# A change to a kernel

A Trainium2 kernel in Tile for eight cores. Each change is traced through the code before it is run; then its result is given, and at the end why.

## The inputs

From the reference program:

~~~python
D_MODEL = 1024
BATCH = 1
SEQ = 1024
DEPTH = 1
CHUNK = 64
D_MIX = D_MODEL
A_HEADS = 8
A_HEAD_DIM = 64
A_WIDTH = A_HEADS * A_HEAD_DIM
IDX_HEADS = 8
IDX_DIM = 32
TOPK_MAX = 256
B_HEADS = 4
B_KEY_DIM = 64
B_VAL_DIM = 128
B_WIDTH = B_HEADS * B_VAL_DIM
B_KEY_WIDTH = B_HEADS * B_KEY_DIM
GATE_RANK = 16
GATE_NORMALIZER = 16.0
N_BUCKETS = 32
MAX_DISTANCE = 128
D_FF = ((8 * D_MODEL + 3 * 256 - 1) // (3 * 256)) * 256
EPS = 1e-6
NEG = -1e30
SPLIT_SIZES = (
    A_WIDTH, A_WIDTH, A_WIDTH,
    IDX_HEADS * IDX_DIM, IDX_DIM, IDX_HEADS,
    B_KEY_WIDTH, B_KEY_WIDTH, B_WIDTH,
    GATE_RANK, B_WIDTH,
)
D_IN = sum(SPLIT_SIZES)
kernel_name = "hymba_dsa_gla_streaming_block"
_drawn_inputs = setup_float32
def setup_float32(seed: int = 0) -> dict:
    key = jax.random.key(0)
    ks = jax.random.split(key, 16)
    f32 = jnp.float32
    nrm = lambda k, shape, s: jax.random.normal(k, shape, f32) * s
    return {
        "x": nrm(ks[0], (BATCH, SEQ, D_MODEL), 1.0),
        "norm_mix": 1.0 + nrm(ks[1], (DEPTH, D_MODEL), 0.02),
        "w_in": nrm(ks[2], (DEPTH, D_MODEL, D_IN), D_MODEL ** -0.5),
        "w_gate_up": nrm(ks[3], (DEPTH, GATE_RANK, B_KEY_WIDTH), GATE_RANK ** -0.5),
        "b_gate": nrm(ks[4], (DEPTH, B_KEY_WIDTH), 0.01),
        "gla_norm": 1.0 + nrm(ks[5], (DEPTH, B_WIDTH), 0.02),
        "w_out": nrm(ks[6], (DEPTH, D_MIX, D_MODEL), D_MIX ** -0.5),
        "rel_bias": nrm(ks[7], (N_BUCKETS, A_HEADS), 0.2),
        "norm_ffn": 1.0 + nrm(ks[8], (DEPTH, D_MODEL), 0.02),
        "w_ffn_gate": nrm(ks[9], (DEPTH, D_MODEL, D_FF), D_MODEL ** -0.5),
        "w_ffn_up": nrm(ks[10], (DEPTH, D_MODEL, D_FF), D_MODEL ** -0.5),
        "w_ffn_down": nrm(ks[11], (DEPTH, D_FF, D_MODEL), D_FF ** -0.5),
        "norm_final": 1.0 + nrm(ks[12], (D_MODEL,), 0.02),
    }
def setup_float32(seed=0):
    import zlib
    import numpy as np
    out = dict(_drawn_inputs(seed))
    spreads = {}
    factors = {'b_gate': 8.0, 'gla_norm': 6.463, 'rel_bias': 4.689, 'norm_ffn': 4.352, 'norm_final': 2.89}
    for name, (base, spread) in spreads.items():
        noise = np.random.default_rng([zlib.crc32(name.encode()), seed]).standard_normal(out[name].shape)
        drawn = base * np.exp(spread * noise) if base else spread * noise
        out[name] = __import__('jax').numpy.asarray(drawn.astype(out[name].dtype))
    for name, factor in factors.items():
        out[name] = (out[name] * factor).astype(out[name].dtype)
    return out
def setup_inputs():
    return {k: jnp.asarray(v).astype(jnp.bfloat16) for k, v in setup_float32(0).items()}
~~~

## The kernel

This version passes the check below. Parts that the changes do not touch are left out, as marked.

~~~python
import math
from contextlib import ExitStack
import ml_dtypes
import numpy as np
import concourse.bass as bass
import concourse.tile as tile
from concourse import mybir
from concourse.libnrt import PhysicalAddress, get_dma_mask_from_physical, logical_to_physical_core_id
F32 = mybir.dt.float32
BF = mybir.dt.bfloat16
AF = mybir.ActivationFunctionType
ALU = mybir.AluOpType
AX = mybir.AxisListType
PSUM = bass.MemoryType.PSUM
NEG = -1e30
GROUP = [list(range(8))]
EPS = 1e-6
C_QA, C_KA, C_VA, C_QI, C_KI, C_WI, C_QB, C_KB, C_VB, C_GD, C_OG, C_END = (
    0, 512, 1024, 1536, 1792, 1824, 1832, 2088, 2344, 2856, 2872, 3384)
def input_shard_spec():
    return {"x": (None, ("core_a", "core_b", "hbm"), None)}
def _bucket(rel):
    n = np.abs(rel)
    nf = np.maximum(n, 1).astype(np.float32)
    large = 8 + (np.log(nf / np.float32(8)) / np.float32(math.log(16)) * np.float32(8)).astype(np.int32)
    return np.where(rel > 0, 16, 0) + np.where(n < 8, n, np.minimum(large, 15))
NR = 7
# ... lines 28 to 56 left out
def kernel(tc, ins, outs):
# ... lines 58 to 61 left out
    fl_d = nc.inline_tensor(fl_np, name="fl_const")
    w_in = ins["w_in"]
    V, S, G, T, SP = nc.vector, nc.scalar, nc.gpsimd, nc.tensor, nc.sync
    with ExitStack() as es:
        pool = es.enter_context(tc.tile_pool(name="p", bufs=1))
        wk2 = es.enter_context(tc.tile_pool(name="wk2", bufs=2))
        big = es.enter_context(tc.tile_pool(name="big", bufs=1))
        psa = es.enter_context(tc.tile_pool(name="psa", bufs=2, space=PSUM))
        psb = es.enter_context(tc.tile_pool(name="psb", bufs=4, space=PSUM))
        dram = es.enter_context(tc.tile_pool(name="dr", bufs=1, space=bass.MemoryType.DRAM))
        E_ = mybir.EngineType
        es.enter_context(tc.manual_schedule(engines={E_.PE, E_.Activation, E_.DVE, E_.Pool, E_.SP}))
        def sb(shape, dt, name):
            return pool.tile(shape, dt, name=name)
        def pa(name="pa"):
            return psa.tile([128, 1024], F32, name=name, tag="pa")
        def pb(name="pb"):
            return psb.tile([128, 512], F32, name=name, tag="pb")
        def pt(name="pt"):
            return psb.tile([128, 512], F32, name=name, tag="pb")[:].bitcast(BF).rearrange("p (k r) -> p k r", k=8)
        done = []
        def after(later, earlier):
            tc.add_manual_dep(later.ins, earlier.ins.name, mybir.DependencyInfo(mybir.DependencyClass.Sync, mybir.DependencyReason.DATA), reason="load order")
# ... lines 85 to 90 left out
        def rt(reg, shape, dt, name, at=None):
            n = 1
            for d in shape[1:]:
                n *= d
            nbytes = (n * (4 if dt == F32 else 2) + 31) // 32 * 32
            if at is not None:
                return big.tile(shape, dt, name=name, offset=at)
            t_ = big.tile(shape, dt, name=name, offset=cur[reg])
            cur[reg] += nbytes
            assert cur[reg] <= lim[reg], (reg, name, cur[reg] - lim[reg])
            return t_
        def load(out, in_, lag=4):
            d_ = SP.dma_start(out=out, in_=in_)
            if len(done) >= lag:
                after(d_, done[-lag])
            done.append(d_)
            return d_
        def small(out, in_):
            return SP.dma_start(out=out, in_=in_)
        woff = [A0]
        def win(c0, c1, name):
            n = c1 - c0
            t_ = big.tile([128, 8, n], BF, name=name, offset=woff[0])
            woff[0] += (8 * n * 2 + 31) // 32 * 32
            return t_, w_in[0, :, c0:c1].rearrange("(k p) c -> p k c", p=128)
        wz = sb([128, 512], BF, "wz")
        V.memset(wz[:].bitcast(F32), 0.0)
        def keep_hot(n, dst, dep=None):
            for i in range(n):
                m_ = T.matmul(dst, lhsT=wz[:, 0:128], rhs=wz[:], start=True, stop=True)
                if dep is not None and i == 0:
                    after(m_, dep)
        hot0 = pb("hot0")
        pid_t = T.partition_id()
        keep_hot(3, hot0[:])
        warm = sb([1, 2], F32, "warm")
        V.memset(warm[:, 0:1], 1.0)
        S.activation(out=warm[:, 1:2], in_=warm[:, 0:1], func=AF.Softplus)
        ident = sb([128, 128], BF, "ident")
        small(ident[:], id_d[:, 0:128])
        xt = sb([128, 1024], BF, "xt")
        small(xt[:], ins["x"][0, :, :])
        g8 = sb([8, 128], BF, "g8")
        small(g8[:], ins["norm_mix"][0, :].rearrange("(k p) -> k p", k=8))
        w_idx, src = win(C_QI, C_QB, "w_idx")
        small(w_idx[:], src)
        gx = sb([8, 128], BF, "gx")
        small(gx[0:8, :], ins["norm_ffn"][0, :].rearrange("(k p) -> k p", k=8))
        w_gd, src = win(C_GD, C_OG, "w_gd")
        small(w_gd[:], src)
        w_b, src_b = win(C_QB, C_VB, "w_b")
        load(w_b[:, 0:4, :], src_b[:, 0:4, :])
        nrow = sb([1, 1024], BF, "nrow")
        small(nrow[:], ins["norm_final"][:].unsqueeze(0))
        nlb = sb([128, 1024], BF, "nlb")
        wgu = sb([16, 256], BF, "wgu")
        small(wgu[:], ins["w_gate_up"][0, :, :])
        bgt = sb([1, 256], BF, "bgt")
        small(bgt[:], ins["b_gate"][0:1, :])
        oht = rt("B", [32, 384], BF, "oht")
        small(oht[:], oh_d[:, :])
        rbt = sb([32, 8], BF, "rbt")
        small(rbt[:], ins["rel_bias"][:, :])
        flip_ = sb([128, 128], BF, "flip_")
        small(flip_[:], id_d[:, 128:256])
        vmt = rt("E", [128, 1024], F32, "vmt")
        cft = sb([128, 385], F32, "cft")
        flt = sb([128, 88], F32, "flt")
        SP.dma_start(out=flt[:], in_=fl_d[bass.ds(SP.partition_id(), 1), :, :].rearrange("o p c -> (o p) c"))
        c16 = sb([128, 128], F32, "c16")
        def tables():
            G.iota(vmt[:], pattern=[[1, 1024]], base=0, channel_multiplier=0, allow_small_or_imprecise_dtypes=True)
            G.tensor_scalar(out=vmt[:], in0=vmt[:], scalar1=-2.0 ** -60, scalar2=None, op0=ALU.mult)
            G.tensor_tensor(out=vmt[:].rearrange("p (j c) -> p j c", j=8), in0=vmt[:].rearrange("p (j c) -> p j c", j=8), in1=flt[:, 68:76].unsqueeze(2).to_broadcast([128, 8, 128]), op=ALU.add)
            G.memset(vmt[0:64, 960:1024], NEG)
            G.memset(c16[:], -1.0 / 16)
            G.memset(cft[:, 384:385], -1.0 / 16)
            G.affine_select(out=cft[:, 0:128], in_=c16[:], pattern=[[1, 128]], base=0, channel_multiplier=-1, compare_op=ALU.is_ge, fill=0.0)
            G.affine_select(out=cft[:, 256:384], in_=c16[:], pattern=[[-1, 128]], base=-1, channel_multiplier=1, compare_op=ALU.is_ge, fill=0.0)
            G.tensor_copy(out=cft[:, 128:256], in_=cft[:, 0:128])
            G.tensor_scalar(out=cft[0:64, 128:256], in0=cft[0:64, 0:128], scalar1=1.0 / 16, scalar2=None, op0=ALU.add)
        kbuf = rt("C", [128, 15, 4, 128], BF, "kbuf")
        VB0 = cur["C"]
        vbuf = rt("C", [128, 15, 512], BF, "vbuf")
        kib = rt("C", [128, 15, 128], BF, "kib")
        nb = rt("D", [128, 8, 256], BF, "nb")
        D1 = cur["D"]
        qz = rt("E", [128, 8, 128], BF, "qz")
        gz = rt("C", [128, 3, 2, 128], BF, "gz")
        epsn = sb([128, 2], F32, "epsn")
        V.memset(epsn[:, 0:1], -0.5)
        V.memset(epsn[:, 1:2], 0.5)
        onesf = sb([128, 128], F32, "onesf")
        V.memset(onesf[:], 1.0)
# ... lines 185 to 190 left out
        G.memset(vbuf[:, 0:7, :].bitcast(F32), 0.0)
        def rstd_of(ss, n, name, eng=V, mul=1.0):
            r_ = sb(list(ss.shape), F32, name + "_r")
            eng.tensor_scalar(out=r_[:], in0=ss, scalar1=n * EPS, scalar2=mul, op0=ALU.add, op1=ALU.mult)
            G.tensor_tensor(out=r_[:], in0=r_[:], in1=epsn[:, 0:1].to_broadcast(list(ss.shape)), op=ALU.pow)
            return r_
# ... lines 197 to 199 left out
        for k in range(8):
            T.transpose(p1[k // 4][:, k % 4, :], xt[:, k * 128:(k + 1) * 128], ident[:])
        sq = rt("B", [128, 1024], BF, "sq")
        ss0 = sb([128, 1], F32, "ss0")
        scr = sb([128, 1024], BF, "scr")
        S.activation(out=sq[:], in_=xt[:], func=AF.Square, accum_out=ss0[:])
        gT = sb([128, 8], F32, "gT")
        V.tensor_copy(out=gT[:], in_=pgT[:, 0:8])
        xT = rt("B", [128, 8, 128], BF, "xT")
        def scale_g(q):
            V.tensor_tensor(out=xT[:, 4 * q:4 * q + 4, :], in0=p1[q][:, 0:4, :], in1=gT[:, 4 * q:4 * q + 4].unsqueeze(2).to_broadcast([128, 4, 128]), op=ALU.mult)
        scale_g(0)
        r0 = rstd_of(ss0[:], 1024, "r0")
        scale_g(1)
        dg = sb([128, 128], F32, "dg")
        V.tensor_scalar(out=dg[:], in0=ident[:], scalar1=r0[:, 0:1], scalar2=32.0, op0=ALU.mult, op1=ALU.mult)
        V.tensor_scalar(out=r0[:], in0=r0[:], scalar1=32.0, scalar2=None, op0=ALU.mult)
        hot0 = pb("hot0")
        keep_hot(2, hot0[:])
        pk = pb()
        for k in range(8):
            for c in range(4):
                T.matmul(pk[32 * c:32 * c + 32, 0:128], lhsT=w_idx[:, k, 256:288], rhs=xT[:, k, :], start=(k == 0), stop=(k == 7), tile_position=(0, 32 * c))
        prb = pb()
        T.matmul(prb[:, 0:128], lhsT=onesf[:], rhs=dg[:], start=True, stop=True)
        rb = sb([128, 128], F32, "rb")
        S.copy(out=rb[:], in_=prb[:, 0:128])
        kis = rt("B", [128, 128], BF, "kis")
        V.tensor_tensor(out=kis[:], in0=pk[:, 0:128], in1=rb[:], op=ALU.mult)
        dmy = sb([128, 4], F32, "dmy")
        S.copy(out=dmy[:, 0:1], in_=kis[:, 0:1])
        S.copy(out=dmy[:, 1:2], in_=dmy[:, 0:1])
        gate2 = S.copy(out=dmy[:, 2:3], in_=dmy[:, 1:2])
        after(load(w_b[:, 4:8, :], src_b[:, 4:8, :]), gate2)
        w_vb, src = win(C_VB, C_GD, "w_vb")
        for kk in (0, 4):
            load(w_vb[:, kk:kk + 4, :], src[:, kk:kk + 4, :])
        with tc.collective(replica_groups=GROUP, shared_outs=[kib[:, 7:15, :]], sems=1) as cc:
            (rs,) = cc.sems
            cc.remote_dma_broadcast_einops(kib[:, 7:15, :], kis[:], remote_sem=rs, repeat="R p f -> S p R f")
            hT = rt("B", [128, 8, 128], BF, "hT")
            G.tensor_tensor(out=hT[:], in0=xT[:], in1=rb[:].unsqueeze(1).to_broadcast([128, 8, 128]), op=ALU.mult)
            pq = pa()
            for t in range(2):
                for k in range(8):
                    T.matmul(pq[:, t * 128:(t + 1) * 128], lhsT=w_idx[:, k, t * 128:(t + 1) * 128], rhs=xT[:, k, :], start=(k == 0), stop=(k == 7))
            for k in range(8):
                T.matmul(pq[:, 256:264], lhsT=xT[:, k, :], rhs=w_idx[:, k, 288:296], start=(k == 0), stop=(k == 7))
            T.transpose(pgT[:, 8:16], gx[:], ident[0:8, 0:8])
            gxT = sb([128, 8], F32, "gxT")
            S.copy(out=gxT[:], in_=pgT[:, 8:16])
            tables()
            pgd = pb()
            for k in range(8):
                T.matmul(pgd[0:16, 0:128], lhsT=w_gd[:, k, :], rhs=xT[:, k, :], start=(k == 0), stop=(k == 7))
            pn = pb()
            T.matmul(pn[0:8, 0:384], lhsT=rbt[:], rhs=oht[:], start=True, stop=True)
            nbs = sb([8, 384], BF, "nbs")
            S.copy(out=nbs[:], in_=pn[0:8, 0:384])
            qT = rt("B", [128, 2, 128], BF, "qT")
            qT2 = rt("B", [128, 2, 128], BF, "qT2")
# ... lines 261 to 264 left out
            pz = pb()
            T.matmul(pz[:, 0:256], lhsT=gd[:], rhs=wgu[:], start=True, stop=False)
            T.matmul(pz[:, 0:256], lhsT=ones2[0:1, :], rhs=bgt[:], start=False, stop=True)
            sp = rt("B", [128, 256], F32, "sp")
            V.tensor_copy(out=qT2[:, :, 64:128], in_=qT[:, :, 64:128])
# ... lines 270 to 273 left out
            for h in range(4, 8):
                S.activation(out=dw[:, h, :], in_=ident[:], func=AF.Copy, scale=wi[:, 0, h // 4, h % 4:h % 4 + 1])
            S.activation(out=sp[:], in_=pz[:, 0:256], func=AF.Softplus, scale=-1.0)
            nbd = dram.tile([8, 384], BF, name="nbd")
            SP.dma_start(out=nbd[:], in_=nbs[:])
            w_k, src = win(C_KA, C_VA, "w_k")
            for kk in (0, 4):
                load(w_k[:, kk:kk + 4, :], src[:, kk:kk + 4, :])
            nbv = nbd[:]
            skew = bass.AP(nbv.tensor, nbv.offset, [[1, 128], [384, 8], [1, 256]])
            SP.dma_start(out=nb[:], in_=skew)
            w_v, src = win(C_VA, C_QI, "w_v")
            for kk in (0, 4):
                load(w_v[:, kk:kk + 4, :], src[:, kk:kk + 4, :])
            w_q, src = win(C_QA, C_KA, "w_q")
            for kk in (0, 4):
                load(w_q[:, kk:kk + 4, :], src[:, kk:kk + 4, :])
            w_og, src = win(C_OG, C_END, "w_og")
            for kk in (0, 4):
                load(w_og[:, kk:kk + 4, :], src[:, kk:kk + 4, :])
            glg = sb([128, 512], BF, "glg")
            load(glg[:], ins["gla_norm"][0, :].partition_broadcast(128))
            cc.wait_inc(rs, 16, acquire=[kib[:, 7:15, :]])
        kwin = rt("B", [128, 8, 128], BF, "kwin")
        V.tensor_copy(out=kwin[:], in_=kib[:, bass.ds(pid_v, 8), :])
        for h in range(4):
            V.tensor_scalar(out=dw[:, h, :], in0=ident[:], scalar1=wi[:, 0, h // 4, h % 4:h % 4 + 1], scalar2=None, op0=ALU.mult)
        hot0 = pb("hot0")
        keep_hot(2, hot0[:])
        x_ = [pb("x_"), pb("x_")]
        units = [(c, t, j) for c in range(2) for t in range(2) for j in range(4)]
        rls = [None] * 16
        rsum = sb([128, 16], F32, "rsum")
        rsw = sb([128, 16], F32, "rsw")
        def qk_pair(u):
            if u % 6 == 4:
                dst = [pb("pd")[:], pb("pd")[:]]
                if u == 4:
                    keep_hot(1, dst[0])
            else:
                d2 = pa("pd")
                dst = [d2[:, 0:512], d2[:, 512:1024]]
            for i in range(2):
                c, t, j = units[u + i]
                js = slice(32 * j, 32 * j + 32)
                kw = kwin[js, c * 4:c * 4 + 4, :].rearrange("p s k -> p (s k)")
                d_ = dst[i]
                if c == 0:
                    T.matmul(d_, lhsT=qT[js, t, :], rhs=kw, start=True, stop=True, tile_position=(32 * j, 0))
                else:
                    T.matmul(d_[:, 0:448], lhsT=qT[js, t, :], rhs=kw[:, 0:448], start=True, stop=True, tile_position=(32 * j, 0))
                    T.matmul(d_[:, 448:512], lhsT=qT2[js, t, :], rhs=kw[:, 448:512], start=True, stop=True, tile_position=(32 * j, 0))
            for i in range(2):
                rls[u + i] = rt("D", [128, 512], BF, f"rl{u + i}", at=D1 + ((u + i) % 8) * 1024)
                if (u % 6, i) in ((0, 0), (0, 1), (4, 0)):
                    S.activation(out=rls[u + i][:], in_=dst[i], func=AF.Relu, accum_out=rsum[:, u + i:u + i + 1])
                else:
                    V.tensor_scalar(out=rls[u + i][:], in0=dst[i], scalar1=0.0, scalar2=None, op0=ALU.max, op1=ALU.add, accum_out=rsum[:, u + i:u + i + 1])
        def add_unit(u):
            c, t, j = units[u]
            T.matmul(x_[c][:], lhsT=dw[:, 4 * t + j, :], rhs=rls[u][:], start=(t == 0 and j == 0), stop=(t == 1 and j == 3))
        ed = rt("B", [128, 256], F32, "ed")
        eb = rt("B", [128, 256], F32, "eb")
        ec = rt("B", [128, 256], F32, "ec")
        en = rt("B", [128, 256], F32, "en")
        dc = sb([128, 2], F32, "dc")
        qk_pair(0)
        qk_pair(2)
        qk_pair(4)
        for q, a_ in ([], [0, 2]), ([6], [1, 3]), ([8, 10], [4, 5, 6, 7]), ([12, 14], range(8, 16)):
            for u in q:
                qk_pair(u)
            for u in a_:
                add_unit(u)
        s12 = sb([128, 4], F32, "s12")
        jv = rt("D", [128, 1024], BF, "jv", at=D1 + 8320)
        ja = rt("D", [128, 1024], BF, "ja", at=D1 + 10368)
        xs = vmt
        me = sb([128, 2], F32, "me")
        mm = sb([128, 2], F32, "mm")
        def stats(c):
            S.activation(out=ja[:, c * 512:(c + 1) * 512], in_=x_[c][:], func=AF.Square, accum_out=s12[:, 2 + c:3 + c])
        def to_sbuf(c):
            cs = slice(c * 512, (c + 1) * 512)
            V.tensor_tensor(out=xs[:, cs], in0=x_[c][:], in1=vmt[:, cs], op=ALU.add)
        stats(0)
        to_sbuf(0)
        V.tensor_tensor_reduce(out=rsw[:], in0=rsum[:], in1=wi[:].rearrange("p c t j -> p (c t j)"), op0=ALU.mult, op1=ALU.add, scale=1.0, scalar=0.0, accum_out=s12[:, 0:1])
        stats(1)
        sg_ = sb([128, 1], F32, "sg_")
        wrr = sb([128, 3 * NR + 1, 2], F32, "wrr")
        wr = wrr[:, 0:NR + 1, :]
        ws = wrr[:, NR + 1:2 * NR + 1, :]
        wd = wrr[:, 2 * NR + 1:3 * NR + 1, :]
        tb = sb([128, 2], F32, "tb")
        pa_ = sb([128, 1], F32, "pa_")
        pb_ = sb([128, 1], F32, "pb_")
        cA = sb([128, 1], F32, "cA")
        cB = sb([128, 1], F32, "cB")
        S.activation(out=dmy[:, 3:4], in_=dmy[:, 2:3], func=AF.Exp, scale=0.0)
        V.tensor_tensor(out=me[:, 0:1], in0=s12[:, 0:1], in1=flt[:, 8:9], op=ALU.mult)
        V.tensor_tensor(out=sg_[:], in0=me[:, 0:1], in1=me[:, 0:1], op=ALU.mult)
        V.tensor_scalar(out=mm[:], in0=flt[:, 16:18], scalar1=me[:, 0:1], scalar2=None, op0=ALU.mult)
        V.scalar_tensor_tensor(out=me[:, 1:2], in0=s12[:, 2:3], scalar=s12[:, 3:4], in1=flt[:, 9:10], op0=ALU.add, op1=ALU.mult)
        V.tensor_scalar(out=sg_[:], in0=me[:, 1:2], scalar1=sg_[:, 0:1], scalar2=0.0, op0=ALU.subtract, op1=ALU.max)
        G.tensor_tensor(out=sg_[:], in0=sg_[:], in1=epsn[:, 1:2], op=ALU.pow)
        to_sbuf(1)
        V.scalar_tensor_tensor(out=tb[:], in0=flt[:, 13:15], scalar=sg_[:, 0:1], in1=mm[:], op0=ALU.mult, op1=ALU.add)
        V.tensor_scalar(out=wrr[:].rearrange("p n c -> p (n c)"), in0=flt[:, 24:24 + 2 * (3 * NR + 1)], scalar1=sg_[:, 0:1], scalar2=None, op0=ALU.mult)
        pc = pa("pc")
        T.matmul(pc[:, 0:256], lhsT=cft[:, 256:384], rhs=sp[:], start=True, stop=True)
        for t in range(2):
            T.matmul(pc[:, 768 + t:769 + t], lhsT=sp[:, t * 128:(t + 1) * 128], rhs=cft[:, 384:385], start=True, stop=True)
        T.matmul(pc[:, 256:512], lhsT=cft[:, 0:128], rhs=sp[:], start=True, stop=True)
        T.matmul(pc[:, 512:768], lhsT=cft[:, 128:256], rhs=sp[:], start=True, stop=True)
        def proj(w, n, out):
            for k in range(8):
                T.matmul(out, lhsT=hT[:, k, :], rhs=w[:, k, 0:n], start=(k == 0), stop=(k == 7))
        def projT(w, out):
            for t in range(4):
                for k in range(8):
                    T.matmul(out[:, t * 128:(t + 1) * 128], lhsT=w[:, k, t * 128:(t + 1) * 128], rhs=hT[:, k, :], start=(k == 0), stop=(k == 7))
        def h_pre():
            st_["qk"], st_["vb"] = pb(), pb()
            proj(w_b, 512, st_["qk"][:])
            proj(w_vb, 512, st_["vb"][:])
        def h0():
            S.activation(out=ed[:], in_=pc[:, 0:256], func=AF.Exp)
            S.activation(out=dc[:], in_=pc[:, 768:770], func=AF.Exp)
            S.activation(out=eb[:], in_=pc[:, 256:512], func=AF.Exp)
            G.tensor_copy(out=sts[:, 256:258], in_=dc[:])
            G.tensor_tensor(out=sts[:, 258:260], in0=dc[:], in1=sts[:, 256:258], op=ALU.subtract)
            st_["k"] = pb()
            projT(w_k, st_["k"])
        def h1():
            S.copy(out=kb[:], in_=st_["qk"][:, 256:512])
            S.mul(out=qb[:], in_=st_["qk"][:, 0:256], mul=0.125)
            S.activation(out=ec[:], in_=pc[:, 512:768], func=AF.Exp)
            G.tensor_tensor(out=kd[:], in0=kb[:], in1=ed[:], op=ALU.mult)
            G.tensor_tensor(out=g4[:, 0, :], in0=qb[:], in1=eb[:], op=ALU.mult)
        def h2():
            S.copy(out=vb[:], in_=st_["vb"][:])
            G.tensor_tensor(out=g4[:, 1, :], in0=qb[:], in1=ec[:], op=ALU.mult)
            pS = pb()
            st_["S"] = pS
            for h in range(4):
                T.matmul(pS[(h % 2) * 64:(h % 2) * 64 + 64, (h // 2) * 128:(h // 2) * 128 + 128], lhsT=kd[:, h * 64:(h + 1) * 64], rhs=vb[:, h * 128:(h + 1) * 128], start=True, stop=True)
            st_["v"] = pb()
            proj(w_v, 512, st_["v"][:])
        def h3():
            S.copy(out=sts[:, 0:256], in_=st_["S"][:, 0:256])
            S.copy(out=ks[:], in_=st_["k"][:].rearrange("p (t r) -> p t r", t=4))
            st_["q"] = pb()
            projT(w_q, st_["q"])
        def q_half(half):
            S.mul(out=qz[:].rearrange("p (t e) r -> p t e r", e=2)[half * 64:(half + 1) * 64, :, half, :],
                  in_=st_["q"][half * 64:(half + 1) * 64, :].rearrange("p (t r) -> p t r", t=4), mul=0.125)
        def h4():
            st_["vs"] = S.copy(out=vs[:], in_=st_["v"][:])
            S.activation(out=en[:], in_=pc[:, 512:768], func=AF.Exp, scale=-1.0)
            st_["og"] = pb()
            proj(w_og, 512, st_["og"][:])
        def h5():
            q_half(0)
            q_half(1)
            p5 = pt()
            st_["p5"] = p5
            for a in range(3):
                for t in range(2):
                    T.transpose(p5[:, a * 2 + t, :], g4[:, a, t * 128:(t + 1) * 128], ident[:])
        def h6():
            S.copy(out=gz[:], in_=st_["p5"][:, 0:6, :].rearrange("p (a t) r -> p a t r", a=3))
        def h_end():
            st_["att"] = pa()
            for h in range(4):
                o_ = (h % 2) * 512 + (h // 2) * 128
                e = slice((h % 2) * 64, (h % 2) * 64 + 64)
                T.matmul(st_["att"][:, o_:o_ + 128], lhsT=gz[e, 2, h // 2, :], rhs=gz[e, 1, h // 2, :], start=True, stop=True, tile_position=((h % 2) * 64, 0))
            S.copy(out=att0[:].rearrange("p (t e) r -> p t e r", e=2), in_=st_["att"][:].rearrange("p (e x) -> p e x", e=2)[:, :, 0:256].rearrange("p e (t r) -> p t e r", t=2))
        st_ = {}
        qb = rt("B", [128, 256], F32, "qb")
# ... lines 455 to 467 left out
        def probe(i):
            st_["probe"] = V.tensor_scalar(out=jv[:], in0=xs[:], scalar1=tb[:, 0:1], scalar2=None, op0=ALU.is_ge, op1=ALU.add, accum_out=cA[:])
            S.activation(out=ja[:], in_=xs[:], func=AF.Sign, bias=tb[:, 1:2], accum_out=cB[:])
        base = [sb([128, 2], F32, f"base{i}") for i in range(2)]
        def rounds(i, hook):
            probe(i)
            V.tensor_tensor(out=base[i % 2][:], in0=tb[:], in1=wd[:, i, :], op=ALU.add)
            if hook:
                hook()
            if i == 5:
                keep_hot(4, hot2[:, 0:512], st_["probe"])
            V.tensor_scalar(out=pa_[:], in0=cB[:], scalar1=-512.5, scalar2=None, op0=ALU.is_ge)
            V.scalar_tensor_tensor(out=pb_[:], in0=cA[:], scalar=255.5, in1=pa_[:], op0=ALU.is_ge, op1=ALU.add)
            V.scalar_tensor_tensor(out=tb[:], in0=ws[:, i, :], scalar=pb_[:, 0:1], in1=base[i % 2][:], op0=ALU.mult, op1=ALU.add)
        hot2 = pa("hot2")
        h_pre()
        KV = [kbuf[:, 7:15, :, :], vbuf[:, 7:15, :]]
# ... lines 485 to 492 left out
        with tc.collective(replica_groups=GROUP, shared_outs=KV + [str_[:]], sems=2) as cc:
# ... lines 494 to 502 left out
            d0 = dm[:, 0, 0:7, :]
            G.tensor_scalar(out=d0, in0=str_[:, 1:8, 256:258], scalar1=-1.0, scalar2=None, op0=ALU.add)
            G.tensor_tensor(out=d0, in0=d0, in1=str_[:, 1:8, 258:260], op=ALU.add)
            G.tensor_tensor(out=d0, in0=d0, in1=flt[:, 1:8].unsqueeze(2).to_broadcast([128, 7, 2]), op=ALU.mult)
            G.tensor_scalar(out=d0, in0=d0, scalar1=1.0, scalar2=None, op0=ALU.add)
            G.tensor_tensor(out=dm[:, 1, 0:7, :], in0=dm[:, 0, 0:7, :], in1=dm[:, 0, 1:8, :], op=ALU.mult)
            G.tensor_tensor(out=dm[:, 2, 0:7, :], in0=dm[:, 1, 0:7, :], in1=dm[:, 1, 2:9, :], op=ALU.mult)
            G.tensor_tensor(out=dm[:, 0, 0:7, :], in0=dm[:, 2, 0:7, :], in1=dm[:, 2, 4:11, :], op=ALU.mult)
            G.tensor_tensor(out=cj[:], in0=dm[:, 0, 0:7, :], in1=flt[:, 0:7].unsqueeze(2).to_broadcast([128, 7, 2]), op=ALU.mult)
            G.affine_select(out=dcj[:], in_=cj[:].rearrange("p j t -> p (j t)").unsqueeze(2).to_broadcast([128, 14, 128]), pattern=[[0, 14], [1, 128]], base=0, channel_multiplier=-1, compare_op=ALU.is_equal, fill=0.0)
            cc.wait_inc(rkv, inc, acquire=KV)
            rounds(5, h5)
            rounds(6, h6)
        cur["A"] = A0
        w_o = rt("A", [128, 8, 1024], BF, "w_o")
        src = ins["w_out"][0, :, :].rearrange("(k p) c -> p k c", p=128)
        for kk in range(0, 8, 2):
            d_ = load(w_o[:, kk:kk + 2, :], src[:, kk:kk + 2, :])
            if kk == 0:
                after(d_, st_["vs"])
        cnt = sb([128, 1], F32, "cnt")
        hi = sb([128, 2], F32, "hi")
        V.scalar_tensor_tensor(out=hi[:, 0:1], in0=wr[:, NR, 0:1], scalar=3.5, in1=tb[:, 0:1], op0=ALU.mult, op1=ALU.add)
        V.tensor_scalar(out=hi[:, 1:2], in0=hi[:, 0:1], scalar1=-1.0, scalar2=None, op0=ALU.mult)
        st_["cnt"] = V.tensor_scalar(out=jv[:], in0=xs[:], scalar1=hi[:, 0:1], scalar2=2.0 * NEG, op0=ALU.is_gt, op1=ALU.mult)
        S.activation(out=ja[:], in_=xs[:], func=AF.Sign, bias=hi[:, 1:2], accum_out=cnt[:])
        h_end()
        oab = sb([128, 1024], BF, "oab")
# ... lines 531 to 534 left out
        G.tensor_scalar(out=ix[:], in0=cnt[:], scalar1=-0.5, scalar2=-257.0, op0=ALU.mult, op1=ALU.add)
        G.tensor_scalar(out=ix[:], in0=ix[:], scalar1=0.0, scalar2=7.0, op0=ALU.max, op1=ALU.min)
        G.tensor_scalar(out=oh8[:], in0=flt[:, 80:88], scalar1=ix[:, 0:1], scalar2=4.0 * NEG, op0=ALU.is_lt, op1=ALU.mult)
        G.affine_select(out=att[:], in_=att0[:], pattern=[[0, 4], [1, 128]], base=0, channel_multiplier=-1, compare_op=ALU.is_ge, fill=0.0)
        def gla_state(pq_):
            for t in range(2):
                for j in range(7):
                    T.matmul(pq_[:, t * 128:(t + 1) * 128], lhsT=dcj[:, 2 * j + t, :], rhs=str_[:, j, t * 128:(t + 1) * 128], start=(j == 0), stop=(j == 6))
            for e in range(2):
                er = slice(e * 64, e * 64 + 64)
                S.copy(out=stb[:].rearrange("p (t e) v -> p t e v", e=2)[er, :, e, :], in_=pq_[er, 0:256].rearrange("p (t v) -> p t v", t=2))
            S.activation(out=oe[:], in_=st_["og"][:], func=AF.Tanh, scale=0.5)
            S.activation(out=oe[:], in_=oe[:], func=AF.Copy, bias=1.0)
            S.copy(out=og[:], in_=st_["og"][:])
            G.tensor_tensor(out=og[:], in0=oe[:], in1=og[:], op=ALU.mult)
        def gla_out(pob):
            for h in range(4):
                T.matmul(pob[:, h * 128:(h + 1) * 128], lhsT=att[:, h, :], rhs=vb[:, h * 128:(h + 1) * 128], start=True, stop=False)
                T.matmul(pob[:, h * 128:(h + 1) * 128], lhsT=gz[:, 0, h // 2, :], rhs=stb[:, h, :], start=False, stop=True)
            S.copy(out=obs[:], in_=pob[:])
            G.tensor_tensor(out=og[:], in0=obs[:], in1=og[:], op=ALU.mult)
            G.tensor_tensor(out=og[:], in0=og[:], in1=glg[:], op=ALU.mult)
        def gla_norm():
            for h in range(4):
                V.scalar_tensor_tensor(out=ja[:, h * 128:(h + 1) * 128], in0=obs[:, h * 128:(h + 1) * 128], scalar=1.0, in1=obs[:, h * 128:(h + 1) * 128], op0=ALU.mult, op1=ALU.mult, accum_out=oss[:, h:h + 1])
            orr = rstd_of(oss[:], 128, "orr", G, 1.0 / 32)
            G.tensor_tensor(out=oab[:, 512:1024].rearrange("p (h d) -> p h d", h=4), in0=og[:].rearrange("p (h d) -> p h d", h=4),
                            in1=orr[:].unsqueeze(2).to_broadcast([128, 4, 128]), op=ALU.mult)
        hot3 = pb("hot3")
        lgs, prs = [None] * 8, [None] * 8
        def logits(h):
            ps = pa()
            lgs[h] = ps
            for c in range(2):
                T.matmul(ps[:, c * 512:(c + 1) * 512], lhsT=qz[:, h, :], rhs=kbuf[:, bass.ds(pid_t + 4 * c, 4), h // 2, :], start=True, stop=(c == 0))
            T.matmul(ps[:, 768:1024], lhsT=flip_[:], rhs=nb[:, h, :], start=False, stop=True)
# ... lines 571 to 587 left out
        def masked_max(h):
            ps = lgs[h]
            V.tensor_tensor_reduce(out=ps[:], in0=ps[:], in1=madd[:], op0=ALU.add, op1=ALU.min, scale=-1.0, scalar=3e38, accum_out=mx[:, h:h + 1])
        def exps(h):
            prs[h] = rt("D", [128, 1024], BF, f"pr{h}", at=D1 + (h % 2) * 2048)
            S.activation(out=prs[h][:], in_=lgs[h][:], func=AF.Exp, bias=mx[:, h:h + 1], scale=-1.0, accum_out=den[:, h:h + 1])
        def flip_p(h, dst):
            for s in range(8):
                T.transpose(dst[:, s, :], prs[h][:, s * 128:(s + 1) * 128], ident[:])
        def evac_p(src, na):
            if na == 2:
                prT = [wk2.tile([128, 6, 128], BF, name="prT"), wk2.tile([128, 2, 128], BF, name="prU")]
            else:
                prT = [rt("D", [128, 8 - na, 128], BF, f"prT{na}", at=D1 + 4096 + na * 512), None]
            if na == 4:
                prT[1] = rt("D", [128, 4, 128], BF, "prU4", at=D1 + 7168)
            if na:
                S.copy(out=prT[1][:], in_=src[:, 8 - na:8, :])
            V.tensor_copy(out=prT[0][:], in_=src[:, 0:8 - na, :])
            return [prT[0][:, s, :] for s in range(8 - na)] + [prT[1][:, s, :] for s in range(na)]
        def weighted(h, prT):
            for s in range(8):
                T.matmul(po[:, h * 64:(h + 1) * 64], lhsT=prT[s], rhs=vbuf[:, bass.ds(pid_t + s, 1), h * 64:(h + 1) * 64], start=(s == 0), stop=(s == 7))
        def heads_out(h0, h1):
            V.tensor_tensor(out=oab[:, h0 * 64:h1 * 64].rearrange("p (h d) -> p h d", d=64), in0=po[:, h0 * 64:h1 * 64].rearrange("p (h d) -> p h d", d=64),
                            in1=rden[:, h0:h1].unsqueeze(2).to_broadcast([128, h1 - h0, 64]), op=ALU.mult)
        def o_flip(ks_, dst):
            for i, k in enumerate(ks_):
                T.transpose(dst[:, i, :], oab[:, k * 128:(k + 1) * 128], ident[:])
        oTs = [None] * 8
        def o_evac(ks_, src):
            t_ = sb([128, len(ks_), 128], BF, f"oT{ks_[0]}")
            S.copy(out=t_[:], in_=src[:, 0:len(ks_), :])
            for i, k in enumerate(ks_):
                oTs[k] = t_[:, i, :]
        def x_in(c):
            T.matmul(pm[c][:], lhsT=ident[:], rhs=xt[:, c * 512:(c + 1) * 512], start=True, stop=False)
        def o_mm1(c, ks_, last=False):
            for k in ks_:
                T.matmul(pm[c][:], lhsT=oTs[k], rhs=w_o[:, k, c * 512:(c + 1) * 512], start=False, stop=(last and k == ks_[-1]))
        def o_mm(ks_):
            o_mm1(0, ks_)
            o_mm1(1, ks_)
# ... lines 631 to 634 left out
        exps(0)
        prT = [None] * 8
        units = [(c, k) for k in (4, 5, 6, 7) for c in (0, 1)]
        def unit():
            c, k = units.pop(0)
            o_mm1(c, [k])
# ... lines 641 to 676 left out
        V.tensor_copy(out=prs7[0][:], in_=pp[:, 0:4, :])
        S.copy(out=prs7[1][:], in_=p7[:, 0:4, :])
        prT[7] = [prs7[i][:, s, :] for i in range(2) for s in range(4)]
        weighted(5, prT[5])
# ... lines 681 to 693 left out
        o_mm([2])
        o_mm1(0, [3], True)
        o_mm1(1, [3], True)
        cur["D"] = D1
        ss1 = sb([128, 2], F32, "ss1")
# ... lines 699 to 705 left out
        def square(c):
            S.activation(out=scr[:, c * 512:(c + 1) * 512], in_=pm[c][:], func=AF.Square, accum_out=ss1[:, c:c + 1])
        def h2_copy(q):
            (S.copy if q > 1 else V.tensor_copy)(out=h2[q][:], in_=pm[q // 2][:, (q % 2) * 256:(q % 2 + 1) * 256])
        def h2_flip(q):
            for k in range(2):
                T.transpose(ph[q][:, k, :], h2[q][:, k * 128:(k + 1) * 128], ident[:])
        def h2_scale(q):
            V.tensor_tensor(out=h2T[q][:], in0=ph[q][:, 0:2, :], in1=gxT[:, 2 * q:2 * q + 2].unsqueeze(2).to_broadcast([128, 2, 128]), op=ALU.mult)
# ... lines 715 to 717 left out
        for c in range(2):
            T.matmul(h2n[c], lhsT=ones2[0:1, :], rhs=nrow[:, c * 512:(c + 1) * 512], start=True, stop=True)
            if c == 0:
                h2_flip(0)
# ... lines 722 to 728 left out
        r1 = rstd_of(ss1[:, 0:1], 1024, "r1")
        V.tensor_scalar(out=r1[:], in0=r1[:], scalar1=32.0, scalar2=None, op0=ALU.mult)
        S.activation(out=dmy[:, 3:4], in_=r1[:], func=AF.Silu)
        for c in range(2):
            V.tensor_copy(out=x1[:, c * 512:(c + 1) * 512], in_=pm[c][:])
# ... lines 734 to 736 left out
        for c in range(11):
            w_ = rt("A" if c < 4 else "B" if c < 10 else "E", [128, 8, 512], BF, f"gu{c}")
            load(w_[:, :, 0:256], ins["w_ffn_gate"][0, :, c * 256:(c + 1) * 256].rearrange("(k p) c -> p k c", p=128), lag=4)
            load(w_[:, :, 256:512], ins["w_ffn_up"][0, :, c * 256:(c + 1) * 256].rearrange("(k p) c -> p k c", p=128), lag=4)
            gut.append(w_)
        for c in range(11):
            wdt.append(big.tile([128, 2, 1024], BF, name=f"wd{c}", offset=C0 + c * 4096))
        for c, a_, b_ in [(c, 0, 1024) for c in range(9)] + [(9, 0, 512), (10, 0, 512), (9, 512, 1024), (10, 512, 1024)]:
            load(wdt[c][:, :, a_:b_], ins["w_ffn_down"][0, c * 256:(c + 1) * 256, a_:b_].rearrange("(k p) c -> p k c", p=128), lag=4)
        aT = rt("D", [128, 22, 128], BF, "aT")
        acts = [None] * 11
        def flip(c):
            p8 = pt()
            for f in range(2):
                T.transpose(p8[:, f, :], acts[c][:, f * 128:(f + 1) * 128], ident[:])
            S.copy(out=aT[:, 2 * c:2 * c + 2, :], in_=p8[:, 0:2, :])
        for c in range(11):
            pg = pb()
# ... lines 755 to 758 left out
            sg = wk2.tile([128, 256], F32, name="sg")
            S.activation(out=sg[:], in_=pg[:, 0:256], func=AF.Silu, scale=r1[:, 0:1])
            if c in (1, 2):
                S.copy(out=nlb[:, (c - 1) * 512:c * 512], in_=h2n[c - 1])
            acts[c] = wk2.tile([128, 256], BF, name="act")
            V.scalar_tensor_tensor(out=acts[c][:], in0=pg[:, 256:512], scalar=r1[:, 0:1], in1=sg[:], op0=ALU.mult, op1=ALU.mult)
        S.activation(out=dmy[:, 2:3], in_=dmy[:, 3:4], func=AF.Sqrt, scale=0.0)
        cols = [(0, 512), (512, 896), (896, 1024)]
        py = [pb("py")[:], pb("py")[:, 0:384], pa("py")[:, 0:128]]
        def down(c, f):
            T.matmul(py[c], lhsT=aT[:, f, :], rhs=wdt[f // 2][:, f % 2, cols[c][0]:cols[c][1]], start=(f == 0), stop=(f == 21))
        cur["A"] = A0
        parts = [(1,), (2,), (3,), (4,), (5,), (6,), (7,)]
        ya = [[rt("A", [128, len(g_), b_ - a_], BF, f"ya{g_[0]}_{a_}") for a_, b_ in cols] for g_ in parts]
        ra = [rt("A", [128, len(g_)], F32, f"ra{g_[0]}") for g_ in parts]
        grp = [(t, t + 1) for t in range(8)]
        yo = [rt("A", [128, b_ - a_, 1024], BF, f"yo{a_}") for a_, b_ in grp]
        x2 = rt("A", [128, 1024], F32, "x2")
        ym = [rt("A", [128, b_ - a_], BF, f"ym{a_}") for a_, b_ in cols]
        for g in range(len(parts)):
            for c in range(3):
# ... lines 780 to 785 left out
        def send(order, late, r_):
            for arm in tc.SwitchCoreId([E_.Pool]):
                rank, node = arm.logical % 8, arm.node_id_4
                phys = [logical_to_physical_core_id(arm.logical - rank + q, node, trn_type="TRN2") for q in range(8)]
                to0 = [get_dma_mask_from_physical(p_, phys[0]) for p_ in phys]
                dst = PhysicalAddress.from_phys(phys[0])
                if rank:
                    g, i = [(g_, p_.index(rank)) for g_, p_ in enumerate(parts) if rank in p_][0]
                    for c in (order if rank < 4 else late):
                        out, in_ = (ra[g][:, i:i + 1], r_[:]) if c == "r" else (ya[g][c][:, i, :], ym[c][:])
                        cc.remote_dma(out, in_, remote_sem=rs[g], pid=dst.pnc, routing_id=dst.rid, dma_engine_mask=to0[rank])
                else:
                    cc.wait_entry_barrier(synchronizes=sum(sent, []))
                    for g, ranks in enumerate(parts):
                        cc.wait_inc(rs[g], 4 * sum(bin(to0[q]).count("1") for q in ranks), acquire=sent[g])
        ss2 = sb([128, 4], F32, "ss2")
        def residual(c):
            cs = slice(*cols[c])
            V.tensor_tensor(out=x2[:, cs], in0=py[c], in1=x1[:, cs], op=ALU.add)
            S.activation(out=scr[:, cs], in_=x2[:, cs], func=AF.Square, accum_out=ss2[:, c:c + 1])
        def gain(c, eng):
            eng.tensor_tensor(out=ym[c][:], in0=x2[:, slice(*cols[c])], in1=nlb[:, slice(*cols[c])], op=ALU.mult)
        for f in range(14):
            if f == 10:
                flip(10)
            for c in range(3):
                down(c, f)
        for c in range(3):
            for f in range(14, 22):
                down(c, f)
        residual(0)
        gain(0, V)
        V.tensor_scalar(out=ss2[:, 3:4], in0=ss2[:, 0:1], scalar1=1.0 / 1024, scalar2=EPS, op0=ALU.mult, op1=ALU.add)
        residual(1)
        residual(2)
        gain(1, V)
        V.scalar_tensor_tensor(out=ss2[:, 3:4], in0=ss2[:, 1:2], scalar=1.0 / 1024, in1=ss2[:, 3:4], op0=ALU.mult, op1=ALU.add)
        gain(2, V)
        r2 = sb([128, 1], F32, "r2")
        S.activation(out=r2[:], in_=ss2[:, 2:3], func=AF.Sqrt, scale=1.0 / 1024, bias=ss2[:, 3:4])
        V.reciprocal(out=r2[:], in_=r2[:])
        send([0, 1, 2, "r"], ["r", 1, 0, 2], r2)
        es2.close()
        o_v = outs[0][0, :, :].rearrange("(r p) f -> p r f", r=8)
        for g, (a_, b_) in enumerate(grp):
            for t in range(a_, b_):
                i = t - a_
                if t:
                    h, j = [(g_, p_.index(t)) for g_, p_ in enumerate(parts) if t in p_][0]
                for c, (c0, c1) in enumerate(cols):
                    src = ya[h][c][:, j, :] if t else ym[c][:]
                    sc = ra[h][:, j:j + 1] if t else r2[:, 0:1]
                    if c == (1 if t < 2 else 0):
                        S.activation(out=yo[g][:, i, c0:c1], in_=src, func=AF.Copy, scale=sc)
                    else:
                        V.tensor_scalar(out=yo[g][:, i, c0:c1], in0=src, scalar1=sc, scalar2=None, op0=ALU.mult)
            SP.dma_start(out=o_v[:, a_:b_, :], in_=yo[g][:])
~~~

## The check

Each version is built for the chip and then run in the instruction-level simulator with its race detector on. The run must end, and the outputs must be finite and agree with the reference within bounds. A version can fail by a data race, a semaphore race, a deadlock, NaN or inf, wrong values, a read of memory that it has not written, or a refusal by the build. The simulator fills memory that was never written with NaN and refuses most reads of bytes that still belong to an earlier tile. Tile gives a tile its slot at its first write; tiles of one tag take their slots in the order in which the code first writes them, while other ready work may be reordered; a deadlock over slots is found when the kernel is built.

## Change 1, to the kernel above

~~~diff
--- before.py
+++ after.py
@@ -126,10 +126,13 @@
         warm = sb([1, 2], F32, "warm")
         V.memset(warm[:, 0:1], 1.0)
         S.activation(out=warm[:, 1:2], in_=warm[:, 0:1], func=AF.Softplus)
+        vmt = rt("E", [128, 1024], F32, "vmt")
+        G.iota(vmt[:], pattern=[[1, 1024]], base=0, channel_multiplier=0, allow_small_or_imprecise_dtypes=True)
+        S.mul(out=vmt[:], in_=vmt[:], mul=-2.0 ** -60)
+        xt = sb([128, 1024], BF, "xt")
+        small(xt[:], ins["x"][0, :, :])
         ident = sb([128, 128], BF, "ident")
         small(ident[:], id_d[:, 0:128])
-        xt = sb([128, 1024], BF, "xt")
-        small(xt[:], ins["x"][0, :, :])
         g8 = sb([8, 128], BF, "g8")
         small(g8[:], ins["norm_mix"][0, :].rearrange("(k p) -> k p", k=8))
         w_idx, src = win(C_QI, C_QB, "w_idx")
@@ -140,6 +143,7 @@
         small(w_gd[:], src)
         w_b, src_b = win(C_QB, C_VB, "w_b")
         load(w_b[:, 0:4, :], src_b[:, 0:4, :])
+        load(w_b[:, 4:6, :], src_b[:, 4:6, :])
         nrow = sb([1, 1024], BF, "nrow")
         small(nrow[:], ins["norm_final"][:].unsqueeze(0))
         nlb = sb([128, 1024], BF, "nlb")
@@ -153,14 +157,11 @@
         small(rbt[:], ins["rel_bias"][:, :])
         flip_ = sb([128, 128], BF, "flip_")
         small(flip_[:], id_d[:, 128:256])
-        vmt = rt("E", [128, 1024], F32, "vmt")
         cft = sb([128, 385], F32, "cft")
         flt = sb([128, 88], F32, "flt")
         SP.dma_start(out=flt[:], in_=fl_d[bass.ds(SP.partition_id(), 1), :, :].rearrange("o p c -> (o p) c"))
         c16 = sb([128, 128], F32, "c16")
         def tables():
-            G.iota(vmt[:], pattern=[[1, 1024]], base=0, channel_multiplier=0, allow_small_or_imprecise_dtypes=True)
-            G.tensor_scalar(out=vmt[:], in0=vmt[:], scalar1=-2.0 ** -60, scalar2=None, op0=ALU.mult)
             G.tensor_tensor(out=vmt[:].rearrange("p (j c) -> p j c", j=8), in0=vmt[:].rearrange("p (j c) -> p j c", j=8), in1=flt[:, 68:76].unsqueeze(2).to_broadcast([128, 8, 128]), op=ALU.add)
             G.memset(vmt[0:64, 960:1024], NEG)
             G.memset(c16[:], -1.0 / 16)
@@ -227,10 +228,8 @@
         kis = rt("B", [128, 128], BF, "kis")
         V.tensor_tensor(out=kis[:], in0=pk[:, 0:128], in1=rb[:], op=ALU.mult)
         dmy = sb([128, 4], F32, "dmy")
-        S.copy(out=dmy[:, 0:1], in_=kis[:, 0:1])
-        S.copy(out=dmy[:, 1:2], in_=dmy[:, 0:1])
-        gate2 = S.copy(out=dmy[:, 2:3], in_=dmy[:, 1:2])
-        after(load(w_b[:, 4:8, :], src_b[:, 4:8, :]), gate2)
+        gate2 = S.copy(out=dmy[:, 0:1], in_=kis[:, 0:1])
+        after(load(w_b[:, 6:8, :], src_b[:, 6:8, :]), gate2)
         w_vb, src = win(C_VB, C_GD, "w_vb")
         for kk in (0, 4):
             load(w_vb[:, kk:kk + 4, :], src[:, kk:kk + 4, :])
@@ -299,7 +298,7 @@
         for h in range(4):
             V.tensor_scalar(out=dw[:, h, :], in0=ident[:], scalar1=wi[:, 0, h // 4, h % 4:h % 4 + 1], scalar2=None, op0=ALU.mult)
         hot0 = pb("hot0")
-        keep_hot(2, hot0[:])
+        keep_hot(1, hot0[:])
         x_ = [pb("x_"), pb("x_")]
         units = [(c, t, j) for c in range(2) for t in range(2) for j in range(4)]
         rls = [None] * 16
@@ -308,8 +307,6 @@
         def qk_pair(u):
             if u % 6 == 4:
                 dst = [pb("pd")[:], pb("pd")[:]]
-                if u == 4:
-                    keep_hot(1, dst[0])
             else:
                 d2 = pa("pd")
                 dst = [d2[:, 0:512], d2[:, 512:1024]]
@@ -325,7 +322,7 @@
                     T.matmul(d_[:, 448:512], lhsT=qT2[js, t, :], rhs=kw[:, 448:512], start=True, stop=True, tile_position=(32 * j, 0))
             for i in range(2):
                 rls[u + i] = rt("D", [128, 512], BF, f"rl{u + i}", at=D1 + ((u + i) % 8) * 1024)
-                if (u % 6, i) in ((0, 0), (0, 1), (4, 0)):
+                if (u % 6, i) in ((2, 0), (2, 1), (4, 0)):
                     S.activation(out=rls[u + i][:], in_=dst[i], func=AF.Relu, accum_out=rsum[:, u + i:u + i + 1])
                 else:
                     V.tensor_scalar(out=rls[u + i][:], in0=dst[i], scalar1=0.0, scalar2=None, op0=ALU.max, op1=ALU.add, accum_out=rsum[:, u + i:u + i + 1])
@@ -337,12 +334,8 @@
         ec = rt("B", [128, 256], F32, "ec")
         en = rt("B", [128, 256], F32, "en")
         dc = sb([128, 2], F32, "dc")
-        qk_pair(0)
-        qk_pair(2)
-        qk_pair(4)
-        for q, a_ in ([], [0, 2]), ([6], [1, 3]), ([8, 10], [4, 5, 6, 7]), ([12, 14], range(8, 16)):
-            for u in q:
-                qk_pair(u)
+        for q, a_ in ((0, []), (2, []), (4, [0, 2]), (6, [1]), (8, [3, 5]), (10, [4, 6]), (12, [8, 7]), (14, [9, 11, 10, 12, 14, 13, 15])):
+            qk_pair(q)
             for u in a_:
                 add_unit(u)
         s12 = sb([128, 4], F32, "s12")
@@ -805,13 +798,13 @@
             S.activation(out=scr[:, cs], in_=x2[:, cs], func=AF.Square, accum_out=ss2[:, c:c + 1])
         def gain(c, eng):
             eng.tensor_tensor(out=ym[c][:], in0=x2[:, slice(*cols[c])], in1=nlb[:, slice(*cols[c])], op=ALU.mult)
-        for f in range(14):
+        for f in range(18):
             if f == 10:
                 flip(10)
             for c in range(3):
                 down(c, f)
         for c in range(3):
-            for f in range(14, 22):
+            for f in range(18, 22):
                 down(c, f)
         residual(0)
         gain(0, V)
~~~

### Trace

1. The diff, hunk by hunk.
 - Hunk 1: `vmt`, its iota and the scaling by `-2.0 ** -60` move ahead of the input loads. The scaling moves from Pool to ScalarE. The `xt` load moves ahead of the `ident` load.
 - Hunk 2: an extra `load` of `w_b[:, 4:6, :]` on the SP queue.
 - Hunk 3: the old `vmt` line and the first two Pool instructions of `tables()` go.
 - Hunk 4: three chained copies into `dmy` columns 0, 1 and 2 become one copy into column 0; the gated load shrinks to `w_b[:, 6:8, :]`.
 - Hunks 5 and 6: fewer `keep_hot` matmuls (`hot0` gets one, and the one into `dst[0]` at u = 4 goes).
 - Hunk 7: ScalarE takes the units with u % 6 == 2 instead of 0; `rls` and `rsum` are touched.
 - Hunk 8: a new interleaving of `qk_pair` and `add_unit`; PSUM tags `pa`, `pb` and the eight `rl` offsets.
 - Hunk 9: the down projection goes k-outer to f = 18 instead of 14.

2. Hunk 1, the address of `vmt`. `rt("E", [128, 1024], F32, ...)` takes `cur["E"]` and adds 4096 bytes. Among the printed calls before the old place, `oht` uses "B" and the windows use `woff`; none uses "E". `qz` remains the next printed "E" tile, so `vmt` keeps its offset. `cur` itself is set up in the lines left out above `rt`, ahead of both places.

3. Hunk 1, values and legality. Is ScalarE allowed to scale here? `S.mul(out=vmt[:], in_=vmt[:], mul=-2.0 ** -60)` is fp32 SBUF to SBUF in place, which that engine supports. The iota gives 0 to 1023, and multiplication by a power of two is exact: element 0 gives zero, element 1023 gives -1023 * 2^-60. The first reader is now the `G.tensor_tensor` in `tables()` that adds `flt[:, 68:76]`; it follows Pool iota, then ACT mul, as tile dependencies on the same tile `vmt`. `G.memset(vmt[0:64, 960:1024], NEG)` still comes after the add. The result is unchanged.

4. Hunk 1, `xt` and `ident`. Each is written by its own `small(...)` before the transposes that read both. Swapping the two allocations only permutes addresses in pool `p`.

5. Hunk 2 and the load chain. Are all eight k slices of `w_b` written? 0:4, 4:6 and 6:8 cover them, disjointly. `done` after them holds three entries, so the gated load has `len(done)` = 2 when it looks and adds no lag edge. The first `w_vb` load sees 3, the second sees 4 and depends on `done[-4]`, the 0:4 load. Every such edge points backwards, and gate2 hangs on `kis`, which needs `w_idx`, `rb` and `pk`, none of which comes from a gated load. No cycle arises.

6. Hunk 4: who now writes the `dmy` columns? The tile is `dmy = sb([128, 4], F32, "dmy")`. Before, the writers were `S.copy(out=dmy[:, 0:1], ...)`, `S.copy(out=dmy[:, 1:2], ...)` and `gate2 = S.copy(out=dmy[:, 2:3], ...)`. Now the only one is `gate2 = S.copy(out=dmy[:, 0:1], in_=kis[:, 0:1])`. Columns 1, 2 and 3 are left as they were.
 The readers in code order: after the scores, `S.activation(out=dmy[:, 3:4], in_=dmy[:, 2:3], func=AF.Exp, scale=0.0)` reads column 2. Much later `S.activation(out=dmy[:, 3:4], in_=r1[:], func=AF.Silu)` writes column 3, and `S.activation(out=dmy[:, 2:3], in_=dmy[:, 3:4], func=AF.Sqrt, scale=0.0)` is the first printed write of column 2.
 So the Exp reads column 2 before any printed write. Three small blocks lie between (lines 261 to 264, 270 to 273 and the unprinted stretches after); the first two sit around `gd`, `wi` and `dw`, and nothing printed suggests a write of `dmy` there.

7. Does `scale=0.0` rescue it? The Trainium skill's page "ScalarE: Activation LUTs" gives the operation as func(scale * in + bias) by one fused multiply-add, and says that for exp a NaN stays NaN. Unwritten SBUF is NaN in the simulator, and 0 * NaN is NaN. The instruction is a table preload whose result, column 3, is overwritten by Silu, so no output would carry the NaN. The read itself is still of bytes of `dmy` nobody wrote, on all 128 partitions, on every schedule.

8. Hunk 8, the rl slots. Slot is unit mod 8. Units 8 and 9 take slots 0 and 1 after adds 0, 2, 1: both earlier owners are consumed. Units 10 and 11 take slots 2 and 3 after adds 3 and 5: 2 and 3 are consumed. Units 12 and 13 take 4 and 5 after 4, 6 and the earlier 5. Units 14 and 15 take 6 and 7 after 8 and 7. Each reuse follows its last PE read in code order, and `jv` starts at D1 + 8320, above the 8192 bytes of slots.

9. Hunk 8, accumulation flags. Bank `x_[0]` receives 0, 2, 1, 3, 5, 4, 6, 7: start at unit 0, stop at unit 7. Bank `x_[1]` receives 8, 9, 11, 10, 12, 14, 13, 15: start at 8, stop at 15. All sixteen occur once, and 8 before 7 concerns two different banks, so no `first_mm` clears the other sum.

10. PSUM slots. First writes of tag `pb` run `hot0`, two `pd` (u = 4), `x_[0]`, two `pd` (u = 10), `x_[1]`, the order as before. With four slots, the u = 10 pair needs two of `hot0`'s slot and the u = 4 pair's slots, freed by rl4 on ACT and rl5 on DVE, whose inputs are earlier PE work. `x_[1]` takes a slot likewise. Tag `pa` alternates u = 0, 2, 6, 8, 12, 14 over two slots, each freed by evacuations that wait only on earlier matmuls and adds. No cycle is seen.

11. Hunks 5 to 7. The removed `keep_hot` matmul into `dst[0]` wrote what the first real `start=True` matmul overwrites; `hot0` is still written once. In hunk 7 every (u, i) still takes exactly one branch, so all sixteen `rsum` columns are filled.

12. Hunk 9. `flip(10)` at f = 10 precedes f = 20 and 21, which use `aT` rows from chunk 10. Each `py[c]` sees f = 0..17 then 18..21: start once, stop once.

13. Weighing. Steps 2 to 5 and 8 to 12 close. Step 6 is certain on any order: the Exp preload reads `dmy[:, 2:3]`, whose only early writer was removed. The forecast is a stop at that activation, reported as a read of never-written memory; the NaN it would make is a second way to name the same event.

Verdict before the run: it reads memory that it has not written, or goes out of bounds (chance of passing: 4 in 100).

### Result

The version read memory that it had not written, or went out of bounds.

~~~text
concourse.bass_interp.WorkerFailure: Worker process crashed during simulation: 1 (exit code 1), 2 (exit code 1), 3 (exit code 1), 4 (exit code 1), 5 (exit code 1), 6 (exit code 1), 7 (exit code 1), 8 (exit code 1)
Worker 1 raised RuntimeError: Attempt to read data for sbuf tensor dmy_249 (id: 44) accessed memory that's uninitialized
(The other workers' errors are in this exception's `raised`, and on stderr.)
~~~

## Trying a fix

Step 6 found it: the message's `dmy_249` is the tile `dmy`, and the read is the `AF.Exp` preload of column 2, which the single remaining copy no longer fills. The preload needs a written column; pointing it at column 0, which `gate2` writes, keeps the shortened copy chain.

~~~diff
--- before.py
+++ after.py
@@ -364,5 +364,5 @@
         cA = sb([128, 1], F32, "cA")
         cB = sb([128, 1], F32, "cB")
-        S.activation(out=dmy[:, 3:4], in_=dmy[:, 2:3], func=AF.Exp, scale=0.0)
+        S.activation(out=dmy[:, 3:4], in_=dmy[:, 0:1], func=AF.Exp, scale=0.0)
         V.tensor_tensor(out=me[:, 0:1], in0=s12[:, 0:1], in1=flt[:, 8:9], op=ALU.mult)
         V.tensor_tensor(out=sg_[:], in0=me[:, 0:1], in1=me[:, 0:1], op=ALU.mult)
~~~

Column 0 is written by `gate2` from a finite `kis`, earlier on the same engine, so the Exp reads initialized bytes. Silu then overwrites column 3 before Sqrt reads it, and no other printed line reads column 1 or 2. The patch adds no tile and no space. What remains is a fault hidden behind this stop, in the new PSUM order or the reused `rl` slots; steps 8 to 12 speak against one, so passing is likely. Chance of passing: 92 in 100.

The patched version passed the check.

The run confirms that this preload was the refused read and that no second fault lay behind it for the check; the patched version was not run on a chip. The patch cures the fault: the Exp now reads a column that `gate2` writes. It adds no order beyond the dependency on `gate2` and gives up no part of the change. Letting the surviving copy write column 2 would be another place to mend, untried here.

## Why change 1 failed

The deciding rule, that an fp32 activation's read of never-written SBUF is refused, comes from the stated check. In the passing kernel the third copy protected the preload.

On a chip the outputs would likely be unharmed (not run): the Exp result goes to column 3, which `S.activation(out=dmy[:, 3:4], in_=r1[:], func=AF.Silu)` overwrites before the only printed reader of that column, so stale bytes reach no output in the printed lines.

The trace in hindsight. The forecast of the trace was right, and step 6 decided it by listing the readers of `dmy` against the writers that were removed. Step 7 holds too: the result of the preload is dead.

One count is false. Step 6 says "Three small blocks lie between", but the printed kernel leaves out only two between the allocation of `dmy` and the Exp, lines 261 to 264 and 270 to 273; the next gap, lines 455 to 467, comes after the Exp. The conclusion of step 6 does not turn on that count.

The patched version passes with the rest of the change in place, which bears out what steps 5 and 8 to 10 say of load order, slots and accumulation, for the simulator only.

To carry over. When a chain of small copies that only delays something is shortened, list every column it wrote and look for later readers of each, including table-preload activations whose value is discarded.
